# A change to a kernel

A Trainium2 kernel in raw Bass. Each change is traced through the code before it is run; then its result is given, and at the end why.

## The inputs

From the reference program:

~~~python
D_MODEL = 2048
BATCH = 1
SEQ = 256
DEPTH = 1
CONV_CH = 1024
CONV_K = 31
N_HEADS = 8
QK_NOPE = 128
QK_ROPE = 64
V_HEAD = 128
QK_HEAD = QK_NOPE + QK_ROPE
Q_LORA = 768
KV_LORA = 512
ATTN_CH = N_HEADS * V_HEAD
MIX_WIDTH = CONV_CH + ATTN_CH
IN_COLS = 2 * CONV_CH + Q_LORA + KV_LORA + QK_ROPE
ROPE_THETA = 10000.0
Q_BLOCK = 128
D_FF = ((8 * D_MODEL // 3 + 255) // 256) * 256
EPS = 1e-6
MIX_WIDTH_2 = D_MODEL
HEAD_DIM = 128
ATTN_WIDTH = MIX_WIDTH_2 // 2
ATTN_HEADS = ATTN_WIDTH // HEAD_DIM
KV_HEADS = 2
GQA_GROUP = ATTN_HEADS // KV_HEADS
WINDOW = 128
ATTN_BLOCK = 128
GLA_WIDTH = MIX_WIDTH_2 - ATTN_WIDTH
GLA_HEADS = 4
GLA_KEY_WIDTH = GLA_WIDTH // 2
GLA_DK = GLA_KEY_WIDTH // GLA_HEADS
GLA_DV = GLA_WIDTH // GLA_HEADS
GLA_DECAY_RANK = 16
GLA_GATE_NORMALIZER = 16.0
GLA_CHUNK = 64
D_FF_2 = 5632
CONV_WIDTH = 3
NORM_EPS = 1e-6
IN_TOTAL = sum(IN_WIDTHS)
_drawn_inputs = setup_inputs
def setup_inputs(seed=0):
    out = dict(first_inputs(seed))
    for name, value in second_inputs(seed + 1).items():
        if name != "x":
            out[name + "_2"] = value
    return out
def setup_inputs(seed=0):
    import zlib
    import numpy as np
    out = dict(_drawn_inputs(seed))
    spreads = {}
    factors = {'conv_ln_b': 3.958,
     'norm1_g_2': 5.277,
     'attn_q_norm_g_2': 8.0,
     'attn_k_norm_g_2': 8.0,
     'attn_sink_2': 8.0,
     'gla_ba_fwd_2': 7.547,
     'gla_ba_bwd_2': 7.451,
     'gla_out_norm_g_2': 8.0,
     'norm2_g_2': 5.915,
     'conv_b_2': 6.333}
    for name, (base, spread) in spreads.items():
        noise = np.random.default_rng([zlib.crc32(name.encode()), seed]).standard_normal(out[name].shape)
        drawn = base * np.exp(spread * noise) if base else spread * noise
        out[name] = __import__('jax').numpy.asarray(drawn.astype(out[name].dtype))
    for name, factor in factors.items():
        out[name] = (out[name] * factor).astype(out[name].dtype)
    return out
~~~

## The kernel

This version passes the check below. Parts that the changes do not touch are left out, as marked.

~~~python
from contextlib import ExitStack
import numpy as np
import concourse.bass as bass
from concourse import mybir
F32 = mybir.dt.float32
F32R = mybir.dt.float32r
I32 = mybir.dt.int32
ALU = mybir.AluOpType
ACT = mybir.ActivationFunctionType
X = mybir.AxisListType.X
P = 128
SEQ = 256
# ... lines 13 to 20 left out
CC = CONV // P
# ... lines 22 to 36 left out
THETA = 10000.0
HD = 128
KVH = 2
GH, DK, DV, RANK, CHUNK = 4, 128, 256, 16, 64
NCH = SEQ // CHUNK
Z2 = 4640
W2 = Z2 // 10
QA, KA, VA, QG, KG, VG, GG, LR = 0, 1024, 1280, 1536, 2048, 2560, 3584, 4608
B2_ORDER = [9, 3, 4, 5, 6, 7, 2, 1, 8, 0]
NORM_WARM = 16, 12
START_WARM = 8, 10
GLA0, GLA_STEP = 51, 5
MIX_FILL = 78
HEAD_ORDER = [4, 5, 6, 7, 0, 1, 2, 3]
PAIR_ORDER = [2, 3, 0, 1]
OUT2_TILES = ([(2, i) for i in range(3)] + [(3, i) for i in range(3)] + [(2, 3), (3, 3)]
              + [(0, i) for i in range(4)] + [(1, i) for i in range(4)])
XT4_ORDER = [4, 5, 6, 7, 0, 1, 2, 3]
SHAPES = []
def _phase(blocks, tiles, width):
    start = len(SHAPES)
    SHAPES.extend([(kc, width(b)) for b in range(blocks) for kc in tiles])
    return start
LATW = Z1 // 3
T_IN1 = _phase(GATES + 3, [2] * 8, lambda b: NB if b < GATES else LATW)
T_UQ = _phase(3, [2] * 3, lambda b: NB)
T_UKV = _phase(4, [2] * 2, lambda b: NB)
T_OUT1 = _phase(8, [2] * 4, lambda b: NB)
OUT1_TILES = ([(n, i) for i in range(4) for n in range(2)] + [(n, i) for n in range(2, 4) for i in range(4)]
              + [(n, i) for n in range(4) for i in range(4)])
SLOTS = 14
SLOT_TILE0 = T_UKV + 2
SLOT_TAPS = [2, 5, 6, 6] + [8] * 7 + [5, 4, 4]
ATT_END = [7, 8, 12, 16]
LN_MEAN, LN_VAR, LN_SPREAD, MIX_VAR = 10, 12, 13, 21
T_FF1 = _phase(2 * FB, [2] * 8, lambda b: NB)
DN_TILES = [2] * 20 + [1] * 4
T_DN1 = _phase(4, DN_TILES, lambda b: NB)
T_IN2 = _phase(10, [2] * 8, lambda b: W2)
T_OUT2 = _phase(8, [2] * 4, lambda b: NB)
T_FF2 = _phase(2 * FB, [2] * 8, lambda b: NB)
# ... lines 78 to 86 stand in the diff
    return T_DN2 + 2 * DN2_PAIRS * g + (2 * b + p if p < 2 else 2 * p + b)
def dn2_order(g):
    return [(0, 0), (1, 0), (0, 1), (1, 1)] + [(p, b) for p in range(2, DN2_PAIRS) for b in range(2)]
G_FF1 = 9
G_IN2 = G_FF1 + FB
G_FF2 = G_IN2 + 5
F_XT1, F_LAT, F_MIX1, F_XT2, F_FF1 = 0, 8, 13, 21, 29
F_XT3 = F_FF1
F_MIX2, F_XT4 = F_XT3 + 8, F_XT3 + 16
def tp_bank(F):
    return 4 + (F + (2 if F >= F_XT3 else 0)) % 4
GAINS = [("pre_mix_norm", KD), ("q_norm", QC), ("kv_norm", KVC), ("conv_b", CC), ("conv_ln_g", CC),
         ("conv_ln_b", CC), ("conv_out_norm", CC), ("attn_out_norm", CC), ("pre_ffn_norm", KD),
         ("norm1_g_2", KD), ("norm2_g_2", KD)]
G_AT, _n = {}, 0
for _name, _k in GAINS:
    G_AT[_name] = _n
    _n += _k
G_ROWS = _n
SMALL = len(GAINS) - 1 + 9
def build(nc, a, out):
    ctx = ExitStack()
    with ctx:
        def sb(name, shape, dt=F32):
            return ctx.enter_context(nc.sbuf_tensor(name, shape, dt))
        def overlay(tensors):
            inner = ExitStack()
            got = [inner.enter_context(nc.sbuf_tensor(n, s, d)) for n, s, d in tensors]
            inner.close()
            return got
        def sem(name):
            return ctx.enter_context(nc.semaphore(name))
        amax = sb("amax", [P, 2, 2, 4])
        asum = sb("asum", [P, 2, 2, 2])
        sinkb = sb("sinkb", [P, HEADS])
        ss = sb("ss", [P, 64])
        x_sb = sb("x_sb", [P, TOK, DM])
        raw = sb("raw", [P, RING, 2, NB])
        w_hi = sb("w_hi", [P, RING, 2, NB], F32R)
        w_lo = sb("w_lo", [P, RING, 2, NB], F32R)
        ident = sb("ident", [P, P])
# ... lines 128 to 227 left out
        comb_ready, comb_hi, comb_split, comb_used = sem("comb_ready"), sem("comb_hi"), sem("comb_split"), sem("comb_used")
        sums_ready, sums_hi, sums_split = sem("sums_ready"), sem("sums_hi"), sem("sums_split")
        first_copied, extra_free = sem("first_copied"), sem("extra_free")
# ... lines 231 to 242 left out
        def dn2_extra(g, n):
            return ps[:, 4 * (1 - g) + n, :]
# ... lines 245 to 396 left out
        def _(pool):
            count = [0]
            def step(ins):
                count[0] += 1
                ins.then_inc(pool_step, 1)
                pool.wait_ge(pool_step, count[0])
# ... lines 403 to 422 left out
            def rotate(part):
                _, h0, n, _, _ = QK_PARTS[part]
# ... lines 425 to 431 left out
                pool.wait_ge(qk_normed, part + 1)
# ... lines 433 to 437 left out
                pool.tensor_tensor(x2, r4, r1, ALU.add).then_inc(rope_ready, 1)
                pool.wait_ge(rope_ready, part + 2)
# ... lines 440 to 451 left out
        def _(pe):
# ... lines 453 to 939 left out
            for g in range(32):
# ... lines 941 to 949 left out
                elif 0 <= (g - 4) // 2 < HEADS:
# ... lines 951 to 999 left out
            def dn2_seven(g, p):
                n, k = seven_count(g, p), SUM_PAIRS.index(p)
                first, last = p == SEVEN[g][0], p == SEVEN[g][-1]
                ca, cb = dn2_tile(g, p, 0), dn2_tile(g, p, 1)
                pe.wait_ge(lo_ready, ca + 1)
                three(dn2_extra(g, 0), a_half(p, 0, 0), in_ring(ca, 0), first, last)
# ... lines 1006 to 1010 left out
                three(dn2_extra(g, 3), a_sum(k, 0), combined(0), first, last)
                three(dn2_extra(g, 2), a_sum(k, 1), combined(1), first, last).then_inc(comb_used, 1)
                pe.wait_ge(comb_split, 2 * n + 2)
                three(dn2_extra(g, 1), a_sum(k, 2), combined(2), first, last)
                three(dn2_bank(g, 1, 0), a_half(p, 1, 1), combined(3), False, False).then_inc(comb_used, 1)
# ... lines 1016 to 1028 left out
            for g in range(2):
                for p, b in dn2_order(g):
# ... lines 1031 to 1034 left out
                    if g == 1 and (p, b) == (0, 0):
                        pe.wait_ge(extra_free, 1)
                    if g == 1 and (p, b) == (SEVEN[1][0], 0):
# ... lines 1038 to 1040 left out
                    if p not in SEVEN[g]:
                        dn2_plain(g, p, b)
                    elif b == 0:
# ... lines 1044 to 1046 left out
        def _(act):
            done = [0]
# ... lines 1049 to 1055 left out
            def hi_upto(n):
                for g in range(done[0], n):
                    split_hi(g, 0)
                done[0] = max(done[0], n)
# ... lines 1060 to 1063 left out
            def step(ins):
                count[0] += 1
                ins.then_inc(act_step, 1)
                act.wait_ge(act_step, count[0])
# ... lines 1068 to 1273 left out
            def y_squares(n, ts=range(TOK)):
# ... lines 1275 to 1281 left out
                elif len(ts) == 1:
# ... lines 1283 to 1339 left out
            done[0] = T_DN1
# ... lines 1341 to 1349 left out
            done[0] = T_IN2
# ... lines 1351 to 1418 left out
            def part_squares(part):
                name, h0, n, p, _ = QK_PARTS[part]
                in_sbuf(act, p, G_IN2)
                in_sbuf(act, p - 1, G_IN2)
                if part >= 2:
                    act.wait_ge(sq_done, 7)
                base = (0, 4, 0, 4)[part]
# ... lines 1426 to 1439 left out
                    ins = act.activation(gb_flat[:, 3584 + t * DV:3584 + (t + 1) * DV],
                                         z2[:, t, QG + h * DV:QG + (h + 1) * DV], ACT.Square,
                                         accum_out=r_of(ss, "gla", t * GH + h, 1))
                    if h < GH - 1:
                        step(ins)
                if h == GH - 1:
                    ins.then_inc(sq_done, 1)
            def split_copy(F, pair_at, bank, after=None):
                act.wait_ge(tp_ready, F + 1)
                if after is not None:
                    act.wait_ge(tile_used, after)
                act.activation(hT_hi[:, 2 * pair_at:2 * pair_at + 2, :], ps[:, bank, :].rearrange("p (c s) -> p c s", c=2),
                               ACT.Copy).then_inc(tp_hi, 1)
            for g in range(43, 80):
                h, k = gla_slot(g - 2)
                if g % 8 == 3 and g > 43:
                    z2_block(g // 8 - 1)
                if k == 0 and 1 <= h <= GH:
                    gla_squares(h - 1)
                if k == 1 and 0 <= h < GH:
                    k_copy(h)
                if g == 60:
                    part_squares(0)
                if g == 68:
                    part_squares(1)
                if g == 76:
                    act.wait_ge(kpe_ready, 4)
                    act.activation(kaT[:].rearrange("p g s -> p (g s)"), ps[:, 6, :], ACT.Copy).then_inc(kpe_ready, 1)
                    for p in (0, 5, 8):
                        in_sbuf(act, p, G_IN2)
                    act.activation(z2[:, :, GG:GG + 2 * NB], z2[:, :, GG:GG + 2 * NB], ACT.Silu).then_inc(gate2_ready, 1)
                hi_upto(T_IN2 + g + 2)
            for g in range(32):
                if 0 <= g - 2 - (MIX_FILL - 80) < 4:
                    n = g - 2 - (MIX_FILL - 80)
                    split_copy(F_MIX2 + n, 4 + n, tp_bank(F_MIX2 + n), T_IN2 + 77 + n)
                if g == 3:
                    z2_block(9)
                if g % 4 == 2 and g // 4 < 4:
                    p = g // 4
                    act.wait_ge(at_T, HEADS + p + 1)
# ... lines 1481 to 1487 stand in the diff
                    i = (g - 5) // 2
                    if 0 <= i < HEADS:
                        act.wait_ge(at_PT, HEADS + i + 1)
                        if i >= 2:
                            act.wait_ge(at_PV, HEADS + i - 1)
                        act.activation(att2_p[:, i % 2].rearrange("p k s -> p (k s)"), ps[:, 6, :], ACT.Copy).then_inc(at_pT, 1)
                    if g % 4 == 1 and 0 <= (g - 9) // 4 < 4:
                        p = (g - 9) // 4
                        split_copy(F_MIX2 + 4 + p, PAIR_ORDER[p], 4)
                    i = (g - 3) // 2
                    if 0 <= i < HEADS:
                        e, h = i % 2, HEAD_ORDER[i]
                        act.wait_ge(at_max, HEADS + i + 1)
                        if i >= 2:
                            act.wait_ge(at_PT, HEADS + i - 1)
                        for t in range(TOK):
                            act.activation(amax[:, e, t, 3:4], sinkb[:, h:h + 1], ACT.Exp, bias=amax[:, e, t, 2:3])
                        for t in range(TOK):
                            ins = act.activation(att2_s[:, e, t, :], ps[:, 5, t * SEQ:(t + 1) * SEQ], ACT.Exp,
                                                 bias=amax[:, e, t, 2:3], scale=float(HD) ** -0.5,
                                                 accum_out=asum[:, e, 0, t:t + 1])
                        ins.then_inc(at_exp, 1)
                i = (g - 6) // 2
                if g % 2 == 0 and 0 <= i < HEADS:
                    e, h = i % 2, HEAD_ORDER[i]
                    act.wait_ge(at_PV, HEADS + i + 1)
                    act.wait_ge(at_sum, HEADS + i + 1)
                    for t in range(TOK):
                        ins = act.activation(z2[:, t, h * HD:(h + 1) * HD],
                                             ps[:, 7, e * SEQ + t * HD:e * SEQ + (t + 1) * HD], ACT.Copy,
                                             scale=asum[:, e, 1, t:t + 1])
                    ins.then_inc(at_out, 1)
                if g >= 29:
                    fill_hi(F_XT4 + g - 29, hT_hi, 2 * XT4_ORDER[g - 29], ("norm2_g_2", 2 * XT4_ORDER[g - 29]))
                hi_upto(min(T_OUT2 + g + 2, T_FF2))
            for n in range(3, 8):
                if n >= 4:
                    act.wait_ge(tile_used, T_FF2)
                fill_hi(F_XT4 + n, hT_hi, 2 * XT4_ORDER[n], ("norm2_g_2", 2 * XT4_ORDER[n]))
                hi_upto(T_FF2 + n + 1)
# ... lines 1528 to 1556 left out
                hi_tiles(T_FF2, 16 * j, 2, 3)
                copy2(j - 1, 1)
                hi_tiles(T_FF2, 16 * j, 3, 6)
                silu2(j - 1)
                hi_tiles(T_FF2, 16 * j, 6, 8)
                center2(j - 1, 1)
                hi_tiles(T_FF2, 16 * j, 8, 11)
                copy2(j, 0)
                hidden_hi(j - 1)
                hi_tiles(T_FF2, 16 * j, 11, 16)
            done[0] = T_DN2
            hi_upto(T_DN2 + 2)
            center2(FB - 1, 0)
            hi_upto(T_DN2 + 3)
            copy2(FB - 1, 1)
            hi_upto(T_DN2 + 6)
            silu2(FB - 1)
            hi_upto(T_DN2 + 8)
            center2(FB - 1, 1, val_end)
            hi_upto(T_DN2 + 11)
            hidden_hi(FB - 1)
            hi_upto(T_DN2 + 12)
            def second_chunk_hi(c):
                s = c % RING
                act.wait_ge(raw_landed[s], landed(c, 0))
                act.wait_ge(tile_used, c - RING + 1)
                act.activation(w_hi[:, s, 1, :], raw[:, s, 1, :], ACT.Copy).then_inc(hi_ready, 1)
            def sums_round(k):
                act.wait_ge(sums_ready, k + 1)
                hi = s_hi0 if k < 4 else s_hi1
                act.activation(hi[:, k % 4], a_sums[:], ACT.Copy).then_inc(sums_hi, 1)
            def comb_round(n):
                for i in range(2):
                    act.wait_ge(comb_ready, 2 * n + i + 1)
                    act.activation(w_comb_hi[:, 2 * i:2 * i + 2, :], w_comb[:, 2 * i:2 * i + 2, :], ACT.Copy).then_inc(comb_hi, 1)
            for g in range(2):
                for p, b in dn2_order(g):
                    c = dn2_tile(g, p, b)
                    if c < T_DN2 + 12:
                        continue
                    if b == 1 and p in SEVEN[g]:
# ... lines 1598 to 1609 stand in the diff
            done = [0]
            count = [0]
            def split_lo(c0, step):
                kc, width = SHAPES[c0]
                s = c0 % RING
                dve.wait_ge(hi_ready, c0 + 1 + step)
                dve.tensor_tensor(w_lo[:, s, :kc, :width], raw[:, s, :kc, :width],
                                  w_hi[:, s, :kc, :width].bitcast(F32), ALU.subtract).then_inc(lo_ready, 1)
            def lo_upto(n):
                for g in range(done[0], n):
                    split_lo(g, 0)
                done[0] = max(done[0], n)
            def lo_tiles(c0, step, lo, hi):
                for g in range(c0 + lo, c0 + hi):
                    split_lo(g, step)
            def step(ins):
                count[0] += 1
                ins.then_inc(dve_step, 1)
                dve.wait_ge(dve_step, count[0])
            def fill_lo(F, hi, lo, k, gain=None, apart=0):
                b = tp_bank(F)
                for i in range(2):
                    if apart and i == 0:
                        dve.wait_ge(first_hi, apart)
                    else:
                        dve.wait_ge(tp_hi, F + 1)
                    if apart and i:
                        b = tp_bank(F + 2)
                    src = ps[:, b, i * SEQ:(i + 1) * SEQ]
                    h = hi[:, k + i, :].bitcast(F32)
                    if gain:
                        at = G_AT[gain[0]] + gain[1] + i
                        ins = dve.scalar_tensor_tensor(out=lo[:, k + i, :], in0=src, scalar=gains[:, at:at + 1],
                                                       in1=h, op0=ALU.mult, op1=ALU.subtract)
                    else:
                        ins = dve.tensor_tensor(lo[:, k + i, :], src, h, ALU.subtract)
                    if apart and i == 0:
                        ins.then_inc(first_chunk, 1)
                ins.then_inc(tp_free, 1)
            def mean_sq(name, width, src=None):
                dve.tensor_scalar(r_of(ms, name), r_of(ss, name) if src is None else src, 1.0 / width, EPS, ALU.mult,
                                  ALU.add).then_inc(ms_ready, 1)
# ... lines 1652 to 1690 left out
            step(dve.tensor_scalar(tt[1], tt[1], ROUND, None, ALU.add))
            step(dve.tensor_scalar(tt[1], tt[1], -ROUND, None, ALU.add))
            lo_upto(14)
            for c in (C1, C2, C3):
                step(dve.scalar_tensor_tensor(out=tt[0], in0=tt[1], scalar=-c, in1=tt[0], op0=ALU.mult, op1=ALU.add))
            dve.tensor_scalar(tt[0], tt[0], PI_IN, -PI_IN, ALU.min, ALU.max).then_inc(trig_arg, 1)
            tap = [0]
            def taps(n):
                for _ in range(n):
# ... lines 1700 to 1710 left out
                    dve.scalar_tensor_tensor(out=cv[:, c, :], in0=uT[:, c, j:j + SEQ],
                                             scalar=convw[:, j * CC + c:j * CC + c + 1], in1=cv[:, c, :],
                                             op0=ALU.mult, op1=ALU.add).then_inc(conv_tap, 1)
                    tap[0] += 1
            for g in range(16, 56):
# ... lines 1716 to 1718 left out
                if g == 23:
                    dve.wait_ge(trig_abs, 1)
                    dve.tensor_scalar(tt[2], tt[1], -1.0, float(np.pi / 2), ALU.mult, ALU.add).then_inc(trig_arg, 1)
# ... lines 1722 to 1730 left out
            dve.tensor_scalar(ms[:, at:at + 2], ss[:, at:at + 2], 1.0 / QL, EPS, ALU.mult, ALU.add)
            dve.tensor_scalar(ms[:, at + 2:at + 4], ss[:, at + 2:at + 4], 1.0 / KVL, EPS, ALU.mult,
                              ALU.add).then_inc(ms_ready, 1)
# ... lines 1734 to 1736 left out
            def rope(dst, src, half, heads, at, tmp):
# ... lines 1738 to 1745 left out
                return dve.tensor_tensor(dst[:, :, :, half:2 * half], dst[:, :, :, half:2 * half], t1, ALU.add)
# ... lines 1747 to 1770 left out
            def attn1_max(h):
# ... lines 1772 to 1775 left out
                step(dve.tensor_tensor(att1_s[:, e, :], ps[:, 5, 0:3 * P], mask1[:], ALU.add))
# ... lines 1777 to 1802 left out
            def chunk_sum(src):
                step(dve.tensor_tensor(lnsq[:, 0:4, :], src[:, 0:4, :], src[:, 4:8, :], ALU.add))
                step(dve.tensor_tensor(lnsq[:, 0:2, :], lnsq[:, 0:2, :], lnsq[:, 2:4, :], ALU.add))
                dve.tensor_tensor(lnsq[:, 0, :], lnsq[:, 0, :], lnsq[:, 1, :], ALU.add).then_inc(ln_dve, 1)
# ... lines 1807 to 1811 left out
            sums = ps[:, 4, 0:SEQ].unsqueeze(1).to_broadcast([P, CC // 2, SEQ])
            for f in range(2):
                half = cv[:, CC // 2 * f:CC // 2 * (f + 1), :]
                dve.scalar_tensor_tensor(out=half, in0=sums, scalar=-1.0 / CONV, in1=half, op0=ALU.mult,
                                         op1=ALU.add).then_inc(ln_centre, 1)
            lo_upto(T_OUT1 + 13)
            for f in range(2):
                c = CC // 2 * f
                dve.wait_ge(ln_square, f + 1)
                step(dve.tensor_tensor(lnsq[:, c:c + 2, :], lnsq[:, c:c + 2, :], lnsq[:, c + 2:c + 4, :], ALU.add))
                step(dve.tensor_tensor(lnsq[:, c, :], lnsq[:, c, :], lnsq[:, c + 1, :], ALU.add))
            dve.tensor_tensor(lnsq[:, 0, :], lnsq[:, 0, :], lnsq[:, CC // 2, :], ALU.add).then_inc(ln_dve, 1)
# ... lines 1824 to 1849 left out
            def conv_half(n, ts=range(TOK)):
                in_sbuf(dve, 14 + n)
                for t in ts:
# ... lines 1853 to 1857 left out
                    dve.scalar_tensor_tensor(out=y, in0=ps[:, 2 * (n % 2) + t, :], scalar=r_of(rstd, "conv", t, 1),
                                             in1=y, op0=ALU.mult, op1=ALU.add).then_inc(y_ready, 1)
# ... lines 1860 to 1873 left out
            def first_blocks_mean(name):
                sums = ss4.rearrange("p (t n) -> p t n", t=TOK)[:, :, 0:3]
                step(dve.tensor_reduce(r_of(ss, name), sums, X, ALU.add))
                step(dve.tensor_scalar(r_of(ms, name), r_of(ss, name), 1.0 / DM, EPS, ALU.mult, ALU.add))
# ... lines 1878 to 1903 left out
            def new_x(name, y, c_next, F, gain, last_gain, gain_at):
                dve.scalar_tensor_tensor(out=r_of(ms, name), in0=ss4.rearrange("p (t n) -> p t n", t=TOK)[:, :, 3],
                                         scalar=1.0 / DM, in1=r_of(ms, name), op0=ALU.mult, op1=ALU.add).then_inc(ms_ready, 1)
                for n in range(9):
# ... lines 1908 to 1911 left out
                    if n < 8:
                        for t in range(TOK):
                            x = x_sb[:, t, n * 2 * P:(n + 1) * 2 * P]
                            ins = dve.scalar_tensor_tensor(out=x, in0=y(t, n), scalar=r_of(rstd, name, t, 1), in1=x,
                                                           op0=ALU.mult, op1=ALU.add)
# ... lines 1917 to 1958 left out
            done[0] = T_DN1
# ... lines 1960 to 1975 left out
            done[0] = T_IN2
# ... lines 1977 to 1983 left out
            new_x("dn1", lambda t, n: y_dn[:, (2 * n + t) * 2 * P:(2 * n + t + 1) * 2 * P], T_IN2, F_XT3, "norm1_g_2",
                  last_gain, 0)
            dve.memset(lrT[:], 1.0).then_inc(consts_ready, 1)
            lo_upto(T_IN2 + 10)
            dve.wait_ge(sq_done, 5)
            mean_sq("x2", DM)
            lo_upto(T_IN2 + 19)
            dve.wait_ge(gl_mm, 2)
            for d in range(2):
                for t in range(TOK):
                    g = gb[:, 0, d, t * NB:(t + 1) * NB]
                    ins = dve.tensor_scalar(g, ps[:, 4 + 2 * d + t, :], -1.0, None, ALU.mult)
            step(ins)
            lo_upto(T_IN2 + 20)
            for d in range(2):
                for t in range(TOK):
                    g = gb[:, 0, d, t * NB:(t + 1) * NB]
                    ins = dve.tensor_tensor(g, ps[:, 4 + 2 * d + t, :], g, ALU.min)
            ins.then_inc(gl_dve, 1)
            lo_upto(T_IN2 + 23)
            dve.wait_ge(gl_act, 3)
            for d in range(2):
                for t in range(TOK):
                    g = gb[:, 0, d, t * NB:(t + 1) * NB]
                    ins = dve.scalar_tensor_tensor(out=g, in0=ps[:, 4 + 2 * d + t, :], scalar=0.0, in1=g,
                                                   op0=ALU.min, op1=ALU.subtract)
            ins.then_inc(gl_dve, 1)
            lo_upto(T_IN2 + 32)
            dve.wait_ge(gl_act, 4)
            for d in range(2):
                b = gb[:, 1, d, :].rearrange("p (g s) -> p g s", s=CHUNK)
                ref, last = (CHUNK // 2, CHUNK - 1) if d == 0 else (CHUNK // 2 - 1, 0)
                for i, r in ((0, ref), (3, last)):
                    ins = dve.tensor_tensor(fac[:, d, i].rearrange("p h (c s) -> p (h c) s", s=CHUNK), b,
                                            b[:, :, r:r + 1].to_broadcast([P, GH * NCH, CHUNK]), ALU.subtract)
                ins.then_inc(fac_diff, 1)
                lo_upto(T_IN2 + 33 + d)
            lo_upto(T_IN2 + 38)
            dve.wait_ge(gl_act, 5)
            for d in range(2):
# ... lines 2024 to 2031 stand in the diff
                if h >= 1:
                    dve.wait_ge(g_O, h)
                for d in range(2):
                    ins = dve.copy_predicated(at_sb[:], gmask[:, d, :].unsqueeze(1).to_broadcast([P, TOK, P]),
                                              ps[:, 4, 2 * d * P:2 * (d + 1) * P].rearrange("p (t s) -> p t s", t=TOK))
                    if d == 0:
                        step(ins)
                ins.then_inc(g_at, 1)
            def gla_states(h, d):
                dve.wait_ge(g_SS, 2 * h + d + 1)
                if h >= 1:
                    dve.wait_ge(g_O, h)
                for n in range(3):
                    c = n if d == 0 else 3 - n
                    new = gla_sum(d, c)
                    if n == 0:
                        ins = dve.tensor_copy(state[:, d, 0, :], new)
                    else:
                        ins = dve.scalar_tensor_tensor(out=state[:, d, n, :], in0=state[:, d, n - 1, :],
                                                       scalar=decay[:, d, h * NCH + c:h * NCH + c + 1], in1=new,
                                                       op0=ALU.mult, op1=ALU.add)
                    if n < 2:
                        step(ins)
                ins.then_inc(g_st, 1)
            def gla_out(h):
                dve.wait_ge(g_O, h + 1)
                dve.tensor_copy(z2[:, :, QG + h * DV:QG + (h + 1) * DV], ps[:, 5, :].rearrange("p (t n) -> p t n", t=TOK))\
                   .then_inc(g_o, 1)
            def part_norm(part):
                name, h0, n, _, gain = QK_PARTS[part]
                dve.wait_ge(late_landed, 16 * 7)
                dve.wait_ge(rstd_ready, r_count(name))
                for t in range(TOK):
                    for h in range(n):
                        q = z2[:, t, (h0 + h) * HD:(h0 + h + 1) * HD]
                        ins = dve.scalar_tensor_tensor(out=q, in0=q, scalar=r_of(rstd, name, t * n + h, 1),
                                                       in1=gqk[:, gain, :], op0=ALU.mult, op1=ALU.mult)
                ins.then_inc(qk_normed, 1)
            step(dve.memset(at_sb[:], 0.0))
            for g in range(42, 80):
# ... lines 2072 to 2081 left out
                if g == 63:
                    part_norm(0)
# ... lines 2084 to 2086 left out
                if g == 71:
                    part_norm(1)
# ... lines 2089 to 2096 left out
                            o = z2[:, t, QG + h * DV:QG + (h + 1) * DV]
                            ins = dve.scalar_tensor_tensor(out=o, in0=o, scalar=r_of(rstd, "gla", t * GH + h, 1),
                                                           in1=gla_g[:], op0=ALU.mult, op1=ALU.mult)
                    step(ins)
                if g in (77, 78):
                    dve.wait_ge(gate2_ready, 1)
                    for h in range(2 * (g - 77), 2 * (g - 77) + 2):
                        o = z2[:, :, QG + h * DV:QG + (h + 1) * DV]
                        dve.tensor_tensor(o, o, z2[:, :, GG + h * DV:GG + (h + 1) * DV], ALU.mult).then_inc(mix2_ready, 1)
                lo_upto(T_IN2 + g + 2)
            def split_rest(F, pair_at, bank):
                dve.wait_ge(tp_hi, F + 1)
                dve.tensor_tensor(hT_lo[:, 2 * pair_at:2 * pair_at + 2, :], ps[:, bank, :].rearrange("p (c s) -> p c s", c=2),
                                  hT_hi[:, 2 * pair_at:2 * pair_at + 2, :].bitcast(F32), ALU.subtract).then_inc(tp_free, 1)
            def half_add(end, b, sem_done):
                dve.wait_ge(tile_used, end)
                x = x_sb[:, :, cols(b)]
                p = 2 * (b % 2)
                dve.tensor_tensor(x, ps[:, p:p + 2, :], x, ALU.add).then_inc(sem_done, 1)
            for g in range(32):
                if 0 <= g - 2 - (MIX_FILL - 80) < 4:
                    n = g - 2 - (MIX_FILL - 80)
                    split_rest(F_MIX2 + n, 4 + n, tp_bank(F_MIX2 + n))
                i = (g - 3) // 2
                if g % 2 == 1 and 0 <= i < HEADS:
                    e, h = i % 2, HEAD_ORDER[i]
                    dve.wait_ge(at_S, HEADS + i + 1)
                    if i >= 2:
                        dve.wait_ge(at_out, HEADS + i - 1)
                    step(dve.tensor_tensor(ps[:, 5, P:3 * P], ps[:, 5, P:3 * P], mask2[:, P:3 * P], ALU.add))
                    step(dve.tensor_reduce(amax[:, e, :, 0:1], ps[:, 5, :].rearrange("p (t s) -> p t s", t=TOK), X, ALU.max))
                    step(dve.tensor_scalar(amax[:, e, :, 1:2], amax[:, e, :, 0:1], float(HD) ** -0.5, sinkb[:, h:h + 1],
                                           ALU.mult, ALU.max))
                    dve.tensor_scalar(amax[:, e, :, 2:3], amax[:, e, :, 1:2], -1.0, None, ALU.mult).then_inc(at_max, 1)
                i = (g - 4) // 2
                if g % 2 == 0 and 0 <= i < HEADS:
                    e = i % 2
                    dve.wait_ge(at_exp, HEADS + i + 1)
                    step(dve.tensor_tensor(asum[:, e, 1, :], asum[:, e, 0, :], amax[:, e, :, 3], ALU.add))
                    dve.reciprocal(asum[:, e, 1, :], asum[:, e, 1, :]).then_inc(at_sum, 1)
                if g == 4:
# ... lines 2138 to 2149 stand in the diff
                if g == 26:
                    half_add(T_OUT2 + 24, 3, x_new)
                if g == 30:
                    half_add(T_OUT2 + 28, 0, x_new)
                if g >= 29:
                    fill_lo(F_XT4 + g - 29, hT_hi, hT_lo, 2 * XT4_ORDER[g - 29], ("norm2_g_2", 2 * XT4_ORDER[g - 29]))
                lo_upto(min(T_OUT2 + g + 2, T_FF2))
            fill_lo(F_XT4 + 3, hT_hi, hT_lo, 2 * XT4_ORDER[3], ("norm2_g_2", 2 * XT4_ORDER[3]))
            lo_upto(T_FF2 + 1)
            half_add(T_OUT2 + 32, 1, x_new)
            for n in range(4, 8):
                lo_upto(T_FF2 + n - 1)
                fill_lo(F_XT4 + n, hT_hi, hT_lo, 2 * XT4_ORDER[n], ("norm2_g_2", 2 * XT4_ORDER[n]))
            lo_upto(T_FF2 + 10)
            dve.wait_ge(sq_done, 11)
            mean_sq("x3", DM)
            lo_upto(T_FF2 + 12)
            dve.wait_ge(gemm_free[0], G_FF2 + 1)
            for n in range(4):
                lo_upto(T_FF2 + 13 + n)
                ins = turn_strips(gate_T[:], raw_s, 4 * n, 4 * n + 4)
            ins.then_inc(gate_turned, 1)
            def value_strips(j, dst, n):
                if n == 0:
                    dve.wait_ge(gemm_free[1], G_FF2 + 1 + j)
                ins = turn_strips(dst[:], raw_s, 4 * n, 4 * n + 4)
                if n == 3:
                    ins.then_inc(value_turned, 1)
            def taps2(j, half, val=val_T):
                dst = cg if half == 0 else cval
                n = 0
                for f in range(2):
                    dve.wait_ge(ct_center, 4 * j + 2 * half + f + 1)
                    for c in range(2 * f, 2 * f + 2):
                        k = 4 * j + c + FC * half
                        src = val[:, c, :] if half else gate_T[:, c, :]
                        ins = dve.scalar_tensor_tensor(out=dst[:, c, 1:SEQ], in0=src[:, 0:SEQ - 1],
                                                       scalar=conv2[:, 0, bass.ts(k, 1)], in1=dst[:, c, 1:SEQ],
                                                       op0=ALU.mult, op1=ALU.add)
                        ins.then_inc(conv2_step, 1)
                    for c in range(2 * f, 2 * f + 2):
# ... lines 2191 to 2193 left out
                        ins = dve.scalar_tensor_tensor(out=dst[:, c, 0:SEQ - 1], in0=src[:, 1:SEQ],
                                                       scalar=conv2[:, 2, bass.ts(k, 1)], in1=dst[:, c, 0:SEQ - 1],
                                                       op0=ALU.mult, op1=ALU.add)
# ... lines 2197 to 2224 left out
            done[0] = T_DN2
# ... lines 2226 to 2232 left out
            product2(FB - 1)
            lo_upto(T_DN2 + 12)
            hidden_lo(FB - 1)
            def second_chunk_lo(c):
                s = c % RING
                dve.wait_ge(hi_ready, c + 1)
                dve.tensor_tensor(w_lo[:, s, 1, :], raw[:, s, 1, :], w_hi[:, s, 1, :].bitcast(F32),
                                  ALU.subtract).then_inc(lo_ready, 1)
            def sums(k):
                p = SUM_PAIRS[k]
                step(dve.tensor_tensor(a_full[:].rearrange("p (c t) s -> p c (t s)", c=2), aT_hi[:, 2 * p:2 * p + 2, :].bitcast(F32),
                                       aT_lo[:, 2 * p:2 * p + 2, :].bitcast(F32), ALU.add))
                a11, a21, a12, a22 = (a_full[:, i, :] for i in range(4))
                s1, s3, s2, s4 = (a_sums[:, i, :] for i in range(4))
                dve.tensor_tensor(s3, a11, a21, ALU.subtract)
                step(dve.tensor_tensor(s1, a21, a22, ALU.add))
                step(dve.tensor_tensor(s2, s1, a11, ALU.subtract))
                dve.tensor_tensor(s4, a12, s2, ALU.subtract).then_inc(sums_ready, 1)
            def sums_rest(k):
                dve.wait_ge(sums_hi, k + 1)
                hi, lo = (s_hi0, s_lo0) if k < 4 else (s_hi1, s_lo1)
                dve.tensor_tensor(lo[:, k % 4], a_sums[:], hi[:, k % 4].bitcast(F32), ALU.subtract).then_inc(sums_split, 1)
            def combine(g, p):
                n = seven_count(g, p)
                sa, sb_ = dn2_tile(g, p, 0) % RING, dn2_tile(g, p, 1) % RING
                for b in range(2):
                    c = dn2_tile(g, p, b)
                    dve.wait_ge(raw_landed[c % RING], landed(c, 0))
                if n:
                    dve.wait_ge(comb_used, 2 * n - 1)
                t1, t3, t2, t4 = (w_comb[:, i, :] for i in range(4))
                dve.tensor_tensor(t1, raw[:, sb_, 0, :], raw[:, sa, 0, :], ALU.subtract)
                dve.tensor_tensor(t3, raw[:, sb_, 1, :], raw[:, sb_, 0, :], ALU.subtract).then_inc(comb_ready, 1)
                dve.wait_ge(comb_ready, 2 * n + 1)
                if n:
                    dve.wait_ge(comb_used, 2 * n)
                step(dve.tensor_tensor(t2, raw[:, sb_, 1, :], t1, ALU.subtract))
                dve.tensor_tensor(t4, raw[:, sa, 1, :], t2, ALU.subtract).then_inc(comb_ready, 1)
            def comb_rest(n):
                for i in range(2):
# ... lines 2273 to 2290 stand in the diff
            for g in range(2):
                for p, b in dn2_order(g):
# ... lines 2293 to 2317 stand in the diff
            half_row(1, 0, 1).then_inc(row_y, 1)
            dve.wait_ge(tile_used, T_END - 2)
            half_row(1, 1, 0).then_inc(row_y, 1)
            dve.wait_ge(tile_used, T_END)
            half_row(1, 1, 1).then_inc(row_y, 1)
_INS = ["x", "positions", "pre_mix_norm", "w_in", "q_norm", "w_uq", "kv_norm", "w_ukv", "conv_w", "conv_b",
        "conv_ln_g", "conv_ln_b", "conv_out_norm", "attn_out_norm", "w_out", "post_mix_norm", "pre_ffn_norm",
        "w_gate", "w_up", "w_down", "post_ffn_norm", "norm1_g_2", "w_in_2", "attn_q_norm_g_2",
        "attn_k_norm_g_2", "attn_sink_2", "gla_wa2_fwd_2", "gla_ba_fwd_2", "gla_wa2_bwd_2", "gla_ba_bwd_2",
        "gla_out_norm_g_2", "w_out_2", "norm2_g_2", "w_up_2", "conv_w_2", "conv_b_2", "w_down_2"]
def inverse_frequencies():
    f = np.float32
    one = f(THETA) ** (-np.arange(0, ROPE, 2, dtype=f) / f(ROPE))
    two = f(1.0) / (f(THETA) ** (np.arange(HD // 2, dtype=f) / f(HD // 2)))
    return np.concatenate([one, two]).astype(f)[None, :]
def kernel(**inputs):
    import concourse.bacc as _bacc
    from concourse.bass_utils import run_bass_kernel_spmd as _run
    nc = _bacc.Bacc("TRN2", target_bir_lowering=False, num_devices=1)
    arrays = {f"in_{name}": np.ascontiguousarray(inputs[name]) for name in _INS}
    arrays["in_inv_freq"] = inverse_frequencies()
    aps = {name[3:]: nc.dram_tensor(name, v.shape, mybir.dt.from_np(v.dtype), kind="ExternalInput").ap()
           for name, v in arrays.items()}
    out = nc.dram_tensor("out_0", (1, SEQ, DM), F32, kind="ExternalOutput").ap()
    build(nc, aps, out)
    r = _run(nc, [arrays], core_ids=[0])
    return r.results[0]["out_0"]
~~~

## The check

Each version is built for the chip and then run in the instruction-level simulator with its race detector on. The run must end, and the outputs must be finite and agree with the reference within bounds. A version can fail by a data race, a semaphore race, a deadlock, NaN or inf, wrong values, a read of memory that it has not written, or a refusal by the build. The simulator fills memory that was never written with NaN and refuses most reads of bytes that still belong to an earlier tile.

## Change 1, to the kernel above

~~~diff
--- before.py
+++ after.py
@@ -78,9 +78,9 @@
 DN2_PAIRS = FC // 2
 T_DN2 = _phase(4, [2] * DN2_PAIRS, lambda b: NB)
 T_END = len(SHAPES)
-SEVEN = [[7, 10, 13, 16, 19], [3, 5, 7, 10, 13, 16, 19]]
-SUM_PAIRS = [7, 10, 13, 16, 19, 3, 5]
-SUM_AT = {6: 0, 8: 1, 11: 2, 14: 3, 17: 4, 20: 5, 21: 6}
+SEVEN = [[6, 9, 11, 14, 16], [3, 6, 9, 11, 14, 16, 18]]
+SUM_PAIRS = [6, 9, 11, 14, 16, 3, 18]
+SUM_AT = {(0, 5): 0, (0, 7): 1, (0, 10): 2, (0, 12): 3, (0, 15): 4, (0, 18): 5, (1, 12): 6}
 def seven_count(g, p):
     return sum(q < p for q in SEVEN[g]) + (len(SEVEN[0]) if g else 0)
 def dn2_tile(g, p, b):
@@ -1481,7 +1481,7 @@
                     if p >= 2:
                         act.wait_ge(at_S, HEADS + 2 * p - 2)
                     act.activation(att2_q[:, p % 2].rearrange("p k s -> p (k s)"), ps[:, 4, :], ACT.Copy).then_inc(at_qk, 1)
-                if g == 3:
+                if g == 4:
                     part_squares(2)
                     part_squares(3)
                 if g % 2 == 1:
@@ -1598,12 +1598,12 @@
                         second_chunk_hi(c)
                     else:
                         split_hi(c, 0)
-                    if g == 0 and b == 1 and p in SUM_AT:
-                        sums_round(SUM_AT[p])
+                    if b == 1 and (g, p) in SUM_AT:
+                        sums_round(SUM_AT[g, p])
                     if b == 1 and p in SEVEN[g]:
                         comb_round(seven_count(g, p))
-                    if b == 1 and p == SEVEN[g][-1]:
-                        act.wait_ge(comb_used, 2 * seven_count(g, p) + 2)
+                    if (p, b) == (SEVEN[g][-1] + 3, 0):
+                        act.wait_ge(comb_used, 2 * seven_count(g, p))
                         act.activation(w_comb[:, 0, :], dn2_extra(g, 0), ACT.Copy).then_inc(first_copied, 1)
         @block.vector
         def _(dve):
@@ -2024,8 +2024,7 @@
                 dve.wait_ge(fac_exp, d + 1)
                 for i, src in enumerate((qT2, kT2, qT2, kT2)):
                     ins = dve.tensor_tensor(fac[:, d, i], fac[:, d, i], src[:], ALU.mult)
-                    if i % 2 == 0:
-                        lo_upto(done[0] + 1)
+                    lo_upto(done[0] + 1)
                 ins.then_inc(fac_ready, 1)
             def gla_mask(h):
                 dve.wait_ge(g_AT, h + 1)
@@ -2138,12 +2137,12 @@
                     dve.wait_ge(sq_done, 10)
                     mean_sq("qb", HD)
                     mean_sq("qc", HD)
-                if g in (5, 6):
-                    part_norm(g - 3)
+                if g in (5, 7):
+                    part_norm(2 + g // 7)
                 if g % 4 == 1 and 0 <= (g - 9) // 4 < 4:
                     p = (g - 9) // 4
                     split_rest(F_MIX2 + 4 + p, PAIR_ORDER[p], 4)
-                if g % 4 == 2 and 1 <= g // 4 <= 4:
+                if g in (7, 10, 14, 18):
                     half_add(T_OUT2 + 4 * (g // 4), g // 4 - 1, half_added)
                 if g == 24:
                     half_add(T_OUT2 + 23, 2, x_new)
@@ -2273,18 +2272,22 @@
                     dve.wait_ge(comb_hi, 2 * n + i + 1)
                     dve.tensor_tensor(w_comb_lo[:, 2 * i:2 * i + 2, :], w_comb[:, 2 * i:2 * i + 2, :],
                                       w_comb_hi[:, 2 * i:2 * i + 2, :].bitcast(F32), ALU.subtract).then_inc(comb_split, 1)
-            def extra_add(g):
-                dve.wait_ge(first_copied, g + 1)
+            def extra_add(g, part):
                 x = [[x_sb[:, t, cols(2 * g + b)] for b in range(2)] for t in range(TOK)]
                 u1, u2, u3, u4 = (w_comb[:, i, :] for i in range(4))
-                dve.tensor_tensor(x[0][0], x[0][0], u1, ALU.add)
-                step(dve.tensor_tensor(u2, dn2_extra(g, 1), u1, ALU.add))
-                dve.tensor_tensor(u4, dn2_extra(g, 3), u2, ALU.add)
-                step(dve.tensor_tensor(u3, dn2_extra(g, 2), u2, ALU.add))
-                dve.tensor_tensor(x[0][1], x[0][1], u4, ALU.add)
-                dve.tensor_tensor(x[1][0], x[1][0], u3, ALU.add)
-                step(dve.tensor_tensor(u1, dn2_extra(g, 3), u3, ALU.add))
-                dve.tensor_tensor(x[1][1], x[1][1], u1, ALU.add).then_inc(extra_free, 1)
+                if part == 0:
+                    dve.wait_ge(first_copied, g + 1)
+                    dve.tensor_tensor(x[0][0], x[0][0], u1, ALU.add)
+                    step(dve.tensor_tensor(u2, dn2_extra(g, 1), u1, ALU.add))
+                elif part == 1:
+                    dve.tensor_tensor(u4, dn2_extra(g, 3), u2, ALU.add)
+                    step(dve.tensor_tensor(u3, dn2_extra(g, 2), u2, ALU.add))
+                elif part == 2:
+                    dve.tensor_tensor(x[0][1], x[0][1], u4, ALU.add)
+                    dve.tensor_tensor(x[1][0], x[1][0], u3, ALU.add)
+                    step(dve.tensor_tensor(u1, dn2_extra(g, 3), u3, ALU.add))
+                else:
+                    dve.tensor_tensor(x[1][1], x[1][1], u1, ALU.add).then_inc(extra_free, 1)
             def half_row(g, t, b):
                 x = x_sb[:, t, cols(2 * g + b)]
                 return dve.tensor_tensor(x, dn2_bank(g, t, b), x, ALU.add)
@@ -2293,25 +2296,28 @@
                     c = dn2_tile(g, p, b)
                     if c < T_DN2 + 12:
                         continue
-                    if b == 0 and g == 0 and p in SUM_AT:
-                        sums(SUM_AT[p])
+                    if b == 0 and (g, p) in SUM_AT:
+                        sums(SUM_AT[g, p])
                     if b == 0 and p in SEVEN[g]:
                         combine(g, p)
                     if b == 1 and p in SEVEN[g]:
                         second_chunk_lo(c)
                     else:
                         split_lo(c, 0)
-                    if b == 1 and g == 0 and p in SUM_AT:
-                        sums_rest(SUM_AT[p])
+                    if b == 1 and (g, p) in SUM_AT:
+                        sums_rest(SUM_AT[g, p])
                     if b == 1 and p in SEVEN[g]:
                         comb_rest(seven_count(g, p))
-                    if b == 1 and p == SEVEN[g][-1] + 1:
-                        extra_add(g)
+                    part = 2 * (p - SEVEN[g][-1] - 3) + b - 1
+                    if part in range(4):
+                        extra_add(g, part)
                     if g == 1 and (p, b) == (1, 0):
                         for n in range(2):
                             dve.wait_ge(tile_used, dn2_tile(0, DN2_PAIRS - 1, n) + 1)
                             half_row(0, 0, n)
                             half_row(0, 1, n).then_inc(row_y, 1)
+            for part in range(4 - 2 * (SEVEN[1][-1] - 17), 4):
+                extra_add(1, part)
             dve.wait_ge(first_half, 3)
             half_row(1, 0, 0)
             dve.wait_ge(first_half, 4)
~~~

### Trace

1. The diff, hunk by hunk.
 - Tables: `SEVEN`, `SUM_PAIRS` and `SUM_AT` change. The keys of `SUM_AT` become `(g, p)`, and its first key is `(0, 5)`.
 - ScalarE: `part_squares(2)` and `part_squares(3)` move from g == 3 to g == 4 (`sq_done`).
 - ScalarE, last GEMM: `sums_round` is keyed by `(g, p)`. The `first_copied` copy moves to `(SEVEN[g][-1] + 3, 0)`, with the `comb_used` threshold 2n in place of 2n + 2.
 - VectorE: the `fac` loop calls `lo_upto` for every i. `part_norm` runs at g 5 and 7, and the first `half_add` at g 7.
 - VectorE: `extra_add` splits into four parts (`w_comb`, `x_sb`, the extra banks, `extra_free`), spread over tiles, with a tail loop for g = 1.
 - VectorE: `sums` and `sums_rest` are keyed by `(g, p)`.

2. Sizes. D_FF_2 = 5632 gives 44 chunks of 128, so `DN2_PAIRS` is 22 and p runs 0 to 21. `dn2_tile` gives T_DN2 + 44g + 2p + b for p >= 2. In g = 0, p = 5 gives tiles +10 and +11, p = 6 gives +12 and +13, and p = 7 gives +14 and +15.

3. Does each sum precede its use? `SUM_PAIRS` in order is 6, 9, 11, 14, 16, 3, 18. The rounds are placed at g0 p = 5, 7, 10, 12, 15 and 18, and at g1 p = 12. Pair 3 is needed at g1 p = 3 and pair 18 at g1 p = 18. On paper each round comes before its pair's first use. Indices k = 4 to 6 land in slots 0 to 2 of `s_hi1`, in range.

4. Are all seven rounds executed? Both the ScalarE and the VectorE loop open with `c = dn2_tile(g, p, b)`, then `if c < T_DN2 + 12:` and `continue`. For (0, 5, 0), c = T_DN2 + 10; for (0, 5, 1), c = T_DN2 + 11. Both are below the bound, so the bodies are skipped. The test `if b == 0 and (g, p) in SUM_AT` is never reached with p = 5, and neither is the ScalarE test with b == 1. The earlier key, 6, was tile +12, exactly the first one let through.

5. Could round 0 be called elsewhere? `sums` is defined after `hidden_lo(FB - 1)`. From there to the loop the printed code holds only definitions, and the loop is printed whole. On ScalarE, `sums_round` is likewise defined just before its loop. So `sums(0)`, `sums_round(0)` and `sums_rest(0)` are never emitted.

6. Semaphore values from there. At (0, 7, 0) VectorE runs `sums(1)`, whose last line does `.then_inc(sums_ready, 1)`: the value becomes 1, not 2. At (0, 7, 1) ScalarE runs `sums_round(1)`, which begins `act.wait_ge(sums_ready, k + 1)` with k = 1, a wait for 2. At (0, 7, 1) VectorE, after `split_lo`, runs `sums_rest(1)`, which waits for `sums_hi` >= 2; `sums_hi` is still 0, since only `sums_round` raises it. The next `sums_ready` increment would come from `sums(2)` at (0, 10, 0), later in the VectorE stream behind that wait. Each engine waits for the other.

7. Can the preceding work reach that point? At p = 6 VectorE runs `combine(0, 6)` with n = 0, which has no `comb_used` wait. ScalarE runs `comb_round(0)`, fed by `comb_ready` 1 and 2, and `comb_rest(0)` follows `comb_hi`. These close. TensorE's waits before reading `s_hi0` are in left-out lines. Whatever they are, TensorE raises neither `sums_ready` nor `sums_hi` in the printed lines, so it cannot release the cycle.

8. `extra_add` parts: `part = 2 * (p - SEVEN[g][-1] - 3) + b - 1`. For g = 0 the last pair is 16: (19,1), (20,0), (20,1) and (21,0) give parts 0, 1, 2 and 3. Complete. For g = 1 the last is 18: (21,0) gives -1 and (21,1) gives 0. The tail is `range(4 - 2 * (18 - 17), 4)` = 2, 3. Part 1 is never emitted, so `u4` and `u3` would hold leftover combined weights and three quarters of the output block would be wrong. A second fault, reached only after step 6.

9. The `first_copied` wait: at g = 0, `seven_count(0, 16)` is 4, so the threshold is 8 while the five combines yield 10. Does the copy overwrite `w_comb[:, 0]` too early? That slice is written by VectorE for the fifth combine and read by ScalarE's own `comb_round(4)` and VectorE's `comb_rest(4)`, all issued pairs earlier. Whether bank `dn2_extra(g, 0)` is final at 8 is less clear: its last contribution at p = 16 comes before the `comb_used` increment 9, so 8 does not cover it by this semaphore. Three pairs later, `split_hi` for (19, 0) in the same stream may wait on a `tile_used` that does cover it, but that body is left out. Open, and later than step 6.

10. Moved squares and norms. At g = 3 ScalarE still emits `at_exp` for i = 0, and `part_squares` at g = 4 precedes nothing VectorE must supply first: VectorE at g = 4 needs `at_exp` HEADS + 1, already issued. `2 + g // 7` gives parts 2 and 3. `half_add` at g = 7 has g // 4 = 1, so it waits for T_OUT2 + 4 with bank pair 0, the same arguments as at g = 6. Closed.

11. `fac` loop: eight extra splits take `done[0]` from T_IN2 + 38 to + 46. ScalarE emits these `hi` tiles by g = 44, while GLA starts at 51, so no cycle appears there.

12. Weighing. Step 6 is certain on every schedule: one round is skipped at build time and both engines block at pair 7 of the first half. The missing part 1 and the early threshold lie beyond it. The forecast is that the run stops with ScalarE waiting for `sums_ready` 2 and VectorE waiting for `sums_hi` 2.

Verdict before the run: it deadlocks (chance of passing: 2 in 100).

### Result

The version deadlocked.

~~~text
DeadlockException: Deadlock detected!
simulate(): machine quiescent with 44 timeline(s) still parked — deadlock:
  core 0 I-10332: parked on SemWait { wait: SyncWait { sync_type: semaphore, id: 184, ant_name: Some("sums_ready"), wait_mode: sem_ge_imm, wait_value: Some(2), wait_reg: None }, receive_overhead_ns: 8 }
  core 0 I-1114: parked on SemWait { wait: SyncWait { sync_type: semaphore, id: 105, ant_name: Some("lo_ready"), wait_mode: sem_ge_imm, wait_value: Some(682), wait_reg: None }, receive_overhead_ns: 0 }
  core 0 I-13080: parked on SemWait { wait: SyncWait { sync_type: semaphore, id: 185, ant_name: Some("sums_hi"), wait_mode: sem_ge_imm, wait_value: Some(2), wait_reg: None }, receive_overhead_ns: 7 }
  core 0 I-13478: parked on SemWait { wait: SyncWait { sync_type: semaphore, id: 96, ant_name: Some("barrier_Pool_Activation_PE_DVE_SP_gather"), wait_mode: sem_ge_imm, wait_value: Some(4), wait_reg: None }, receive_overhead_ns: 8 }
  core 0 I-7242: parked on SemWait { wait: SyncWait { sync_type: semaphore, id: 186, ant_name: Some("sums_split"), wait_mode: sem_ge_imm, wait_value: Some(1), wait_reg: None }, receive_overhead_ns: 29 }
[cut]
~~~

## Trying a fix

Steps 4 to 6 hold: `sums_ready` 2 is ScalarE, `sums_hi` 2 VectorE, `sums_split` 1 likely TensorE; the list is cut. Round 0 needs an emitted tile: key `(0, 6)`, before its use. Step 8's missing part 1 also needs mending, plus an `extra_free` wait before `half_row` rereads `x_sb`.

~~~diff
--- before.py
+++ after.py
@@ -81,5 +81,5 @@
 SEVEN = [[6, 9, 11, 14, 16], [3, 6, 9, 11, 14, 16, 18]]
 SUM_PAIRS = [6, 9, 11, 14, 16, 3, 18]
-SUM_AT = {(0, 5): 0, (0, 7): 1, (0, 10): 2, (0, 12): 3, (0, 15): 4, (0, 18): 5, (1, 12): 6}
+SUM_AT = {(0, 6): 0, (0, 7): 1, (0, 10): 2, (0, 12): 3, (0, 15): 4, (0, 18): 5, (1, 12): 6}
 def seven_count(g, p):
     return sum(q < p for q in SEVEN[g]) + (len(SEVEN[0]) if g else 0)
@@ -2317,6 +2317,7 @@
                             half_row(0, 0, n)
                             half_row(0, 1, n).then_inc(row_y, 1)
-            for part in range(4 - 2 * (SEVEN[1][-1] - 17), 4):
+            for part in range(3 - 2 * (SEVEN[1][-1] - 17), 4):
                 extra_add(1, part)
+            dve.wait_ge(extra_free, 2)
             dve.wait_ge(first_half, 3)
             half_row(1, 0, 0)
~~~

Tile T_DN2 + 12 passes the guard, and `sums(0)` precedes `combine(0, 6)`, so rounds count 1 to 7. The tail becomes parts 1, 2, 3, and `extra_free` reaches 2. The `comb_used` threshold is 10 at p = 19, since `seven_count(0, 19)` is 5. Left-out TensorE waits may still assume all seven sums exist in the first half, and `w_comb` is now written two tiles earlier, over memory whose overlays are not printed. A pass is more likely than not. Chance of passing: 77 in 100.

The patched version passed the check.

The run confirms that key `(0, 6)` clears the deadlock and that the full patched version stays within bounds; it was not run on a chip. The fault is cured. Round 0 gives up its place one pair ahead of its use. The worries over left-out TensorE waits and overlays were guesses that the pass did not bear out. The tail's part 1 and the `extra_free` wait were not run alone, so the need for that wait is not proven.

## Why change 1 failed

Each round's waits count on every earlier round, so a key that names a skipped tile breaks the later rounds; this comes from the `k + 1` thresholds in the code. Before the change the first key stood on the first tile let through. The missing increments are absent from the program itself, so a chip would hang too; the Trainium skill's page on debugging hangs names unsatisfiable semaphore waits as a cause.

The trace in hindsight. The forecast of the trace was right, and steps 4 to 6 decided it.

Step 9 is false: "`seven_count(0, 16)` is 4, so the threshold is 8". The copy now runs at p = 19, where `seven_count(0, 19)` is 5 and the threshold 10, the same as the old 2 * 4 + 2. Its doubt about an early copy, and the "early threshold" of step 12, rest on that error.

Step 11 is false: "eight extra splits". There are eight in all, four of them added; the end at T_IN2 + 46 is right.

Step 8's second fault is real in the code, but no run reached it. In the patched version the tail is `range(3 - 2 * (18 - 17), 4)`, parts 1, 2 and 3.

To carry over. When a table keyed by loop position schedules counted semaphore rounds, check each key against the loop's skip bound, since one skipped round leaves every later wait one count short.
